# A change to a kernel

A Trainium2 kernel in Tile. Each change is traced through the code before it is run; then its result is given, and at the end why.

## The inputs

From the reference program:

~~~python
D_MODEL = 1024
BATCH = 1
SEQ = 256
DEPTH = 2
GRID_W = 64
CTX_LEN = 256
WIN_H = 8
WIN_W = 16
HD_A = 64
H_A = D_MODEL // 2 // HD_A
H_B = 4
DV_B = D_MODEL // 2 // H_B
DK_B = DV_B // 2
MLSTM_CHUNK = 64
HD_C = 128
H_C = D_MODEL // HD_C
KV_C = max(H_C // 4, 1)
Q_BLOCK = 128
ROPE_THETA = 10000.0
N_EXPERTS = 16
N_GROUPS = 4
EXP_PER_GROUP = N_EXPERTS // N_GROUPS
TOP_K = 2
D_FF_EXPERT = D_MODEL // 2
N_EVEN = (DEPTH + 1) // 2
N_ODD = DEPTH // 2
D_MIX = H_A * HD_A + H_B * DV_B
SIZES_EVEN = (H_A * HD_A, H_A * HD_A, H_A * HD_A,
              H_B * DK_B, H_B * DK_B, H_B * DV_B, H_B * DV_B, 4 * H_B)
D_IN_EVEN = sum(SIZES_EVEN)
SIZES_ODD = (H_C * HD_C, KV_C * HD_C, KV_C * HD_C)
D_IN_ODD = sum(SIZES_ODD)
EPS = 1e-6
NEG_BIG = -1e30
N_HEADS = 8
HEAD_DIM = 128
N_KV_HEADS = 2
ROPE_FRACTION_DIV = 4
ROPE_THETA_2 = 500000.0
IDX_HEADS = 8
IDX_DIM = 64
TOPK_MAX = 256
CONF_WIDTH = D_MODEL
CONF_KERNEL = 31
SC_WIDTH = D_MODEL
SC_KERNEL = 3
FFN_DIM = 2816
def setup_inputs(seed=0):
    out = dict(first_inputs(seed))
    for name, value in second_inputs(seed + 1).items():
        if name != "x":
            out[name + "_2"] = value
    return out
def setup_inputs(seed=0):
    import zlib
    import numpy as np
    out = dict(_drawn_inputs(seed))
    spreads = {}
    factors = {'na_q_norm_g': 8.0,
     'na_k_norm_g': 7.615,
     'na_rpb': 8.0,
     'gqa_q_norm_g': 5.25,
     'gqa_k_norm_g': 5.199,
     'q_norm_g_2': 5.98,
     'k_norm_g_2': 5.862,
     'conf_conv_b_2': 4.98,
     'conf_ln_b_2': 8.0,
     'ffn_conv_b_2': 4.958}
    for name, (base, spread) in spreads.items():
        noise = np.random.default_rng([zlib.crc32(name.encode()), seed]).standard_normal(out[name].shape)
        drawn = base * np.exp(spread * noise) if base else spread * noise
        out[name] = __import__('jax').numpy.asarray(drawn.astype(out[name].dtype))
    for name, factor in factors.items():
        out[name] = (out[name] * factor).astype(out[name].dtype)
    return out
~~~

## The kernel

This version passes the check below. Parts that the changes do not touch are left out, as marked.

~~~python
from contextlib import ExitStack
import numpy as np
import concourse.bass as bass
import concourse.tile as tile
from concourse import mybir
F32 = mybir.dt.float32
F32R = mybir.dt.float32r
BF = mybir.dt.bfloat16
I32 = mybir.dt.int32
AF = mybir.ActivationFunctionType
ALU = mybir.AluOpType
AX = mybir.AxisListType
PSUM = bass.MemoryType.PSUM
P = 128
D = 1024
KD = D // P
EPS = 1e-6
BIG = 1e30
PICKED = -3.0e38
class Core:
    def __init__(self, tc, ctx, ins):
        self.tc, self.nc, self.ins = tc, tc.nc, ins
        nc = self.nc
        pool = lambda name, bufs, **kw: ctx.enter_context(tc.tile_pool(name=name, bufs=bufs, **kw))
        self.between = None
        self.tmp_pool = lambda name: tc.tile_pool(name=name, bufs=1, reuse_waits="tile")
        self.const = pool("const", 1)
# ... lines 28 to 37 left out
        self.ident = c.tile([P, P], F32, name="ident")
        nc.sync.dma_start(self.ident, ins["c_ident"])
        self.identb = c.tile([P, P], BF, name="identb")
        nc.vector.tensor_copy(self.identb, self.ident)
        self.ones = c.tile([P, P], F32, name="ones")
        nc.gpsimd.memset(self.ones, 1.0)
        self.mhalf = c.tile([P, 64], F32, name="mhalf")
        nc.gpsimd.memset(self.mhalf, -0.5)
    def h_tiles(self, T):
        return tuple(self.hpool.tile([P, KD, T], F32R, name=n, tag=n) for n in ("hh", "hl"))
    def acc(self, name="acc"):
        return self.acc_p.tile([P, 512], F32, name=name, tag="acc")
    def ps(self, name="ps"):
        return self.ps_p.tile([P, 512], F32, name=name, tag="ps")
    def raw(self, more=None):
        self.turn = (self.turn + 1) % (self.RAW + (self.MORE if more else 0))
        if self.turn < self.RAW:
            return self.raw_p.tile([P, 2, 512], F32, name="raw", tag="raw")
        return more.tile([P, 2, 512], F32, name="rawm", tag="rawm", bufs=self.MORE)
    def load(self, src, n):
        raw = self.raw()
        self.nc.sync.dma_start(raw[:, :, :n], src.rearrange("(k p) n -> p k n", p=P))
        return raw
    def split_w(self, raw, n=512):
        nc = self.nc
        h = self.wh_p.tile([P, 2, 512], F32R, name="wh", tag="wh")
        l = self.wl_p.tile([P, 2, 512], F32R, name="wl", tag="wl")
        with self.tc.high_priority():
            nc.scalar.copy(h[:, :, :n], raw[:, :, :n])
            nc.vector.tensor_tensor(l[:, :, :n], raw[:, :, :n], h[:, :, :n], op=ALU.subtract)
        return h, l
    def chunks(self, w, n, raws=None):
        for k in range(0, w.shape[0] // P, 2):
            raw = raws.pop(0) if raws else self.load(w[k * P:(k + 2) * P, :], n)
            yield (k, *self.split_w(raw, n))
            if self.between:
                self.between()
    def mm3(self, out, a, b, start, stop):
        nc = self.nc
        nc.tensor.matmul(out, a[0], b[0], start=start, stop=False, skip_group_check=True)
        nc.tensor.matmul(out, a[0], b[1], start=False, stop=False, skip_group_check=True)
        nc.tensor.matmul(out, a[1], b[0], start=False, stop=stop, skip_group_check=True)
    def lin_tok(self, x, w, n, tiles, outs, raws=None):
        nk = w.shape[0] // P
        for k0, h, l in self.chunks(w, n, raws):
            for t, out in zip(tiles, outs):
                for k in range(2):
                    a = [v[:, k0 + k, t * P:(t + 1) * P] for v in x]
                    self.mm3(out, a, (h[:, k, :n], l[:, k, :n]), k0 + k == 0, k0 + k == nk - 1)
    def lin_feat(self, x, w, n, T, out, t0=0, raws=None):
        nk = w.shape[0] // P
        for k0, h, l in self.chunks(w, n, raws):
            for j in range(n // P):
                o, first = out(j)
                for k in range(2):
                    a = (h[:, k, j * P:(j + 1) * P], l[:, k, j * P:(j + 1) * P])
                    b = [v[:, k0 + k, t0:t0 + T] for v in x]
                    self.mm3(o, a, b, first and k0 + k == 0, k0 + k == nk - 1)
    def lin_feat2(self, x, w, n, raws=None):
        banks = [self.acc().rearrange("p (j t) -> p j t", j=2) for _ in range(n // 256)]
        self.lin_feat(x, w, n, 256, lambda j: (banks[j // 2][:, j % 2, :], j % 2 == 0), raws=raws)
        return banks
    def split(self, h, l, src, scale=None):
        nc = self.nc
        if scale is None:
            nc.scalar.copy(h, src)
            nc.vector.tensor_tensor(l, src, h, op=ALU.subtract)
        else:
            nc.scalar.activation(h, src, AF.Copy, scale=scale)
            nc.vector.scalar_tensor_tensor(l, src, scale, h, op0=ALU.mult, op1=ALU.subtract)
    def transpose(self, out, in_):
        n = in_.partition_size() if hasattr(in_, "partition_size") else in_.shape[0]
        self.nc.tensor.transpose(out, in_, self.ident[:n, :n])
    def rsqrt_small(self, out, ms, n):
        self.nc.gpsimd.tensor_tensor(out, ms, self.mhalf[:, :n], op=ALU.pow)
class Stats:
    def __init__(self, c):
        self.c = c
        self.tot = c.st_p.tile([P, 512], F32, name="tot", tag="st")
        self.fresh = True
        self.left = {}
    def add(self, i, x):
        c, nc = self.c, self.c.nc
        _, n, w = x.shape
        sq = c.const.tile([P, 512], F32, name="sq", tag="sq", bufs=3)
# ... lines 123 to 131 left out
    def rstd(self, i, n=1):
        c, nc = self.c, self.c.nc
        assert not any(self.left[i + j] for j in range(2 * n))
        r = c.const.tile([P, 4], F32, name="rstd", tag="rstd", bufs=2)
# ... lines 136 to 145 left out
NQ, NKV, NI = 1024, 256, 584
O_KV = NQ
O_I = NQ + 2 * NKV
O_A = O_I + NI
O_C = O_A + 2048
O_G = O_C + 3072
FF = 2816
NF = FF // P
TAPS = 31
def cols2():
    at, n = {}, 0
    for name, w in (("n1", 8), ("cw", 8 * TAPS), ("cb", 8), ("lg", 8), ("lb", 8), ("sw", 24), ("n2", 8),
                    ("fw", 3 * 2 * NF), ("fb", 2 * NF)):
        at[name] = (n, w)
        n += w
    return at, n
def block2_layer(c, L, x, w, st):
    nc, tc = c.nc, c.tc
    T = 256
    at, ncol = cols2()
    split = at["n2"][0]
    def tmp(shape=(P, 2, T), name="t2"):
        return s.tile(list(shape), F32, name=name, tag="t2", bufs=6)
    def tma(shape=(P, 2, T), name="ta"):
        return s.tile(list(shape), F32, name=name, tag="ta", bufs=7)
    def norm_split(gname, st):
        hh = s.tile([P, KD, T], F32R, name="hh")
        hl = s.tile([P, KD, T], F32R, name="hl")
        r = st.rstd(0)[0]
        for k in range(KD):
            t = s.tile([P, T], F32, name="nt", tag="nt", bufs=3)
            nc.vector.scalar_tensor_tensor(t, x[:, k, :], g(gname, k), r, op0=ALU.mult, op1=ALU.mult)
            c.split(hh[:, k, :], hl[:, k, :], t)
        return hh, hl
    with ExitStack() as ctx:
        s = ctx.enter_context(c.tmp_pool(name=f"b2_{L}"))
        col = s.tile([P, split], F32, name="col")
        nc.sync.dma_start(col, w["cols"][:, :split])
        g = lambda name, i: col[:, at[name][0] + i:at[name][0] + i + 1]
        gqk = s.tile([P, 2, P], F32, name="gqk")
        nc.sync.dma_start(gqk, w["qkg"])
        h = norm_split("n1", st)
        W = w["w_in"]
        cw2 = s.tile([P, 8 * TAPS], F32, name="cw2")
        nc.vector.tensor_scalar(cw2, col[:, at["cw"][0]:at["cw"][0] + 8 * TAPS], 0.5, None, op0=ALU.mult)
        conf = s.tile([P, 8, T], F32, name="conf")
        aps = []
        def conv_in(j):
# ... lines 194 to 200 left out
            for b in range(2):
                tg = tmp()
                nc.scalar.activation(tg, ga[b], AF.Tanh, scale=0.5)
                ap = s.tile([P, 2, T + TAPS - 1], F32, name="ap", tag="ap", bufs=4)
# ... lines 205 to 208 left out
        qk = s.tile([P, 2, 10, P], F32, name="qk")
        v = s.tile([P, 2, 256], F32, name="v")
        ix = s.tile([P, 2, NI], F32, name="ix")
        ms = s.tile([P, 2, 10], F32, name="ms")
        rs = s.tile([P, 2, 10], F32, name="rs")
        def qk_heads(ps, t, h0, n, gi):
            sq = tma((P, 4, P))
            pv = ps[:, :n * P].rearrange("p (h d) -> p h d", d=P)
            nc.scalar.activation(sq[:, :n, :], pv, AF.Square)
            m = ms[:, t, h0:h0 + n]
            nc.vector.tensor_reduce(m, sq[:, :n, :], axis=AX.X, op=ALU.add)
            nc.vector.tensor_scalar(m, m, 1.0 / P, EPS, op0=ALU.mult, op1=ALU.add)
            c.rsqrt_small(rs[:, t, h0:h0 + n], m, n)
            for i in range(n):
                nc.vector.scalar_tensor_tensor(qk[:, t, h0 + i, :], pv[:, i, :], rs[:, t, h0 + i:h0 + i + 1],
                                               gqk[:, gi, :], op0=ALU.mult, op1=ALU.mult)
# ... lines 225 to 239 left out
        for (xv, nh, half, off) in ((ix[:, :, :576].rearrange("p t (h d) -> p t h d", d=64), 9, 8, 64),
# ... lines 241 to 243 left out
            for t in range(2):
                ta, tb = tma((P, 10, 32)), tma((P, 10, 32))
                bc = lambda a: a.unsqueeze(1).to_broadcast((P, nh, a.shape[-1]))
                xr = xv[:, t, :nh, :2 * half]
                A, B = ta[:, :nh, :2 * half], tb[:, :nh, :2 * half]
# ... lines 249 to 252 left out
        iw = s.tile([P, 2, 8], F32, name="iw")
        nc.vector.tensor_scalar(iw, ix[:, :, 576:584], 8.0 ** -0.5 * 64.0 ** -0.5, None, op0=ALU.mult)
        iqT = s.tile([P, 4, T], F32, name="iqT")
        ikT = s.tile([P, T], F32, name="ikT")
# ... lines 257 to 267 left out
        maskb = s.tile([P, 2, T], BF, name="maskb")
        for t in range(2):
            n = (t + 1) * P
            sc = s.tile([P, T], F32, name="sc", tag="sc", bufs=1)
            for hd in range(8):
# ... lines 273 to 278 left out
                nc.vector.scalar_tensor_tensor(sc[:, :n], rel[:, :n], iw[:, t, hd:hd + 1],
                                               c.caus[:, t, :n] if hd == 0 else sc[:, :n],
                                               op0=ALU.mult, op1=ALU.add)
            top = s.tile([P, 8], F32, name="top", tag="top", bufs=2)
            for r in range(8):
                nc.vector.max(top, sc[:, :n])
                nc.vector.match_replace(sc[:, :n], top, sc[:, :n], PICKED)
            nc.vector.tensor_scalar(sc[:, :n], sc[:, :n], PICKED, BIG, op0=ALU.is_equal, op1=ALU.mult)
            nc.vector.scalar_tensor_tensor(maskb[:, t, :n], sc[:, :n], -BIG, c.caus[:, t, :n],
                                           op0=ALU.add, op1=ALU.add)
        qT = s.tile([P, 8, T], F32, name="qT")
        kT = s.tile([P, 2, T], F32, name="kT")
        for t in range(2):
            for j in range(3):
                ps = c.ps()
                n = 4 if j < 2 else 2
                for i in range(n):
                    c.transpose(ps[:, i * P:(i + 1) * P], qk[:, t, 4 * j + i, :])
                dst = qT[:, 4 * j:4 * j + 4, t * P:(t + 1) * P] if j < 2 else kT[:, :, t * P:(t + 1) * P]
                nc.scalar.copy(dst, ps[:, :n * P].rearrange("p (i q) -> p i q", q=P))
        scale = P ** -0.5
        for t in range(2):
            n = (t + 1) * P
            for hp in range(4):
# ... lines 303 to 308 left out
                mx = s.tile([P, 2], F32, name="mx", tag="mx", bufs=2)
                nc.vector.tensor_reduce(mx, ps[:, :, :n], axis=AX.X, op=ALU.max)
                nc.vector.tensor_scalar(mx, mx, -scale, None, op0=ALU.mult)
                sm = s.tile([P, 2], F32, name="sm", tag="sm", bufs=2)
# ... lines 313 to 332 left out
        sch = s.tile([P, 8, T], F32R, name="sch", tag="bh")
        scl = s.tile([P, 8, T], F32R, name="scl", tag="bl")
        for j in range(2):
# ... lines 336 to 343 left out
            for b in range(2):
                cx = s.tile([P, 2, T + 2], F32, name="cx", tag="cx", bufs=1)
# ... lines 346 to 357 left out
        mg = s.tile([P, 8, T], F32, name="mg")
        def gates(i):
            out = []
            for j in range(2):
                c0 = O_G + i * 1024 + j * 512
                ba = c.lin_feat2(h, W[:, c0:c0 + 512], 512)
                gt = s.tile([P, 4, T], F32, name="gt", tag="gt", bufs=2)
                for b in range(2):
                    nc.scalar.activation(gt[:, 2 * b:2 * b + 2, :], ba[b], AF.Tanh, scale=0.5)
                out.append(gt)
            return out
        def branch(gt, xs, wt, first):
            for j in range(2):
                ba = c.lin_feat2(xs, wt[:, j * 512:(j + 1) * 512], 512)
                for b in range(2):
                    k = 4 * j + 2 * b
                    gk = gt[j][:, 2 * b:2 * b + 2, :]
                    if first:
                        nc.vector.scalar_tensor_tensor(mg[:, k:k + 2, :], gk, 1.0, ba[b], op0=ALU.add, op1=ALU.mult)
                    else:
                        t_ = tmp()
                        nc.vector.scalar_tensor_tensor(t_, gk, 1.0, ba[b], op0=ALU.add, op1=ALU.mult)
                        nc.vector.tensor_tensor(mg[:, k:k + 2, :], mg[:, k:k + 2, :], t_, op=ALU.add)
        gt = gates(2)
        branch(gt, (sch, scl), w["w_sc_out"], True)
        oh = s.tile([P, 8, T], F32R, name="oh", tag="bh")
        ol = s.tile([P, 8, T], F32R, name="ol", tag="bl")
# ... lines 385 to 388 left out
        for k in range(8):
            y = conf[:, k, :]
            for tap in range(TAPS):
                wv = cw2[:, k * TAPS + tap:k * TAPS + tap + 1]
                src = aps[k // 2][:, k % 2, tap:tap + T]
                if tap == 0:
                    nc.scalar.activation(y, src, AF.Identity, bias=g("cb", k), scale=wv)
                else:
                    nc.vector.scalar_tensor_tensor(y, src, wv, y, op0=ALU.mult, op1=ALU.add)
        tot = c.ps("tot")
        for k in range(KD):
            nc.tensor.matmul(tot[:, :T], c.ones, conf[:, k, :], start=k == 0, stop=k == KD - 1)
        mu = s.tile([P, T], F32, name="mu", tag="nt", bufs=3)
# ... lines 402 to 408 left out
        ch = s.tile([P, 8, T], F32R, name="ch", tag="bh")
        cl = s.tile([P, 8, T], F32R, name="cl", tag="bl")
        for k in range(KD):
            t_ = s.tile([P, T], F32, name="nt", tag="nt", bufs=3)
# ... lines 413 to 418 left out
        mh = s.tile([P, 8, T], F32R, name="mh", tag="bh")
        ml = s.tile([P, 8, T], F32R, name="ml", tag="bl")
        for k in range(0, KD, 2):
            c.split(mh[:, k:k + 2, :], ml[:, k:k + 2, :], mg[:, k:k + 2, :], scale=0.5)
        st = Stats(c)
# ... lines 424 to 429 left out
    with ExitStack() as ctx:
        s = ctx.enter_context(c.tmp_pool(name=f"f2_{L}"))
        col = s.tile([P, ncol - split], F32, name="col")
        nc.sync.dma_start(col, w["cols"][:, split:])
        g = lambda name, i: col[:, at[name][0] - split + i:at[name][0] - split + i + 1]
        h = norm_split("n2", st)
        fh = s.tile([P, NF, T], F32R, name="fh")
        fl = s.tile([P, NF, T], F32R, name="fl")
        def conv(ps, dst, f0):
            u = s.tile([P, 2, T + 2], F32, name="u", tag="u", bufs=2)
            nc.gpsimd.memset(u[:, :, :2], 0.0)
            nc.scalar.copy(u[:, :, 2:], ps)
            for i in range(2):
                f = f0 + i
                nc.scalar.activation(dst[:, i, :], ps[:, i, :], AF.Identity, bias=g("fb", f), scale=g("fw", 3 * f + 2))
                for tap in (1, 0):
                    nc.vector.scalar_tensor_tensor(dst[:, i, :], u[:, i, tap:tap + T], g("fw", 3 * f + tap),
                                                   dst[:, i, :], op0=ALU.mult, op1=ALU.add)
        for j0 in range(0, NF, 4):
            n = min(4, NF - j0) * P
            c0 = j0 * P
            gs = []
            ba = c.lin_feat2(h, w["w_up"][:, c0:c0 + n], n)
            for b in range(n // 256):
                t_ = s.tile([P, 2, T], F32, name="ga", tag="ga", bufs=4)
# ... lines 455 to 457 left out
            for b in range(n // 256):
                va = s.tile([P, 2, T], F32, name="va", tag="va", bufs=2)
                conv(ba[b], va, NF + j0 + 2 * b)
                th = s.tile([P, 2, T], F32, name="fth", tag="fth", bufs=2)
# ... lines 462 to 464 left out
                c.split(fh[:, k:k + 2, :], fl[:, k:k + 2, :], th)
        st = Stats(c) if L == 0 else None
        for j in range(2):
            ba = c.lin_feat2((fh, fl), w["w_down"][:, j * 512:(j + 1) * 512], 512)
# ... lines 469 to 474 left out
def block2_consts(c, pool):
    nc = c.nc
    c.rope2 = pool.tile([P, 2, 96], F32, name="rope2")
    nc.sync.dma_start(c.rope2, c.ins["c_rope2"])
    c.caus = pool.tile([P, 2, 256], F32, name="caus")
    nc.sync.dma_start(c.caus, c.ins["c_caus"])
def to_feature_major(c, xt, x, st, i0):
    nc = c.nc
    for t in range(2):
        for j in range(2):
            ps = c.ps()
            for i in range(4):
                c.transpose(ps[:, i * P:(i + 1) * P], xt[:, t, (4 * j + i) * P:(4 * j + i + 1) * P])
            xv = x[:, 4 * j:4 * j + 4, t * P:(t + 1) * P]
            nc.vector.tensor_copy(xv, ps.rearrange("p (i q) -> p i q", q=P))
            st.add(i0 + t, xv)
def to_token_major(c, pool, x, t0, dst):
    nc = c.nc
    for t in range(2):
        xt = pool.tile([P, D], F32, name="xt", tag="xt", bufs=3)
        for j in range(2):
            ps = c.ps()
            for i in range(4):
                c.transpose(ps[:, i * P:(i + 1) * P], x[:, 4 * j + i, t0 + t * P:t0 + (t + 1) * P])
            nc.vector.tensor_copy(xt[:, 4 * j * P:(4 * j + 4) * P], ps)
        nc.sync.dma_start(dst[t * P:(t + 1) * P, :], xt)
E_IN = 3088
NEG_START = -3.0e38
def silu_cols(c):
    nc = c.nc
    cs = c.b1.tile([P, KD, 32], F32, name="cs")
    nc.gpsimd.memset(cs, 0.0)
    cv = c.b1.tile([P, KD, 2], F32, name="cv")
    nc.sync.dma_start(cv, c.ins["c_both"])
    th = c.b1.tile([P, KD, 2], F32, name="cth")
    nc.scalar.activation(th, cv, AF.Tanh, scale=0.5)
    nc.vector.tensor_scalar(th, th, 0.5, 0.5, op0=ALU.mult, op1=ALU.add)
    nc.vector.tensor_tensor(cs[:, :, :2], th, cv, op=ALU.mult)
    c.cs = cs
class Mods:
    def __init__(self, c, L):
        self.c, self.L = c, L
        self.m = c.b1.tile([P, 48, 2], F32, name=f"mod{L}")
        self.b = c.b1.tile([P, 48], F32, name=f"adab{L}")
        c.nc.sync.dma_start(self.b, c.ins[f"adab_{L}"])
    def part(self, sc, bank, slots=()):
        c, nc = self.c, self.c.nc
        w = c.ins["ada_w"][self.L]
        o = bank()
        for k in range(KD):
            src = w[k * P:(k + 1) * P, sc * 2048:(sc + 1) * 2048].rearrange("p (g n) -> p g n", g=4)
            raw = slots[k] if k in slots else [c.raw(), c.raw()]
            for a in range(2):
                nc.sync.dma_start(raw[a], src[:, 2 * a:2 * a + 2, :])
            for g in range(4):
                nc.tensor.matmul(o[32 * g:32 * g + 32, :], c.cs[:, k, :], raw[g // 2][:, g % 2, :], start=k == 0,
                                 stop=k == KD - 1, skip_group_check=True)
            if k < KD - 1:
                yield
        row = c.const.tile([P, 512], F32, name="adarow", tag="sq", bufs=3)
        nc.scalar.copy(row, o)
        pt = c.ps("adat")
        for j in range(4):
            c.transpose(pt[:, j * P:(j + 1) * P], row[:, j * P:(j + 1) * P])
        src = pt.rearrange("p (j g r) -> p g j r", g=4, r=32)[:, :, :, 0:2]
        dst = self.m[:, 16 * sc:16 * sc + 16, :].rearrange("p (g j) r -> p g j r", g=4)
        bias = self.b[:, 16 * sc:16 * sc + 16].rearrange("p (g j) -> p g j", g=4)
        for r in range(2):
            nc.vector.tensor_tensor(dst[:, :, :, r], src[:, :, :, r], bias, op=ALU.add)
        yield
    def col(self, i, k, r):
        return self.m[:, 8 * i + k, r:r + 1]
    def scale(self, name, i, gain):
        nc = self.c.nc
        a = self.c.b1.tile([P, KD, 2], F32, name=f"{name}{self.L}")
        for r in range(2):
            nc.vector.scalar_tensor_tensor(a[:, :, r], self.m[:, 8 * i:8 * i + 8, r], 1.0, gain,
                                           op0=ALU.add, op1=ALU.mult)
        return a
def modulate(c, s, segs, A, mods, shift, put):
    for k in range(KD):
        for i, (x, r, rstd) in enumerate(segs):
            t = s.tile([P, 256], F32, name="nt", tag="nt", bufs=3)
            c.nc.vector.scalar_tensor_tensor(t, x[:, k, :], A[:, k, r:r + 1], rstd, op0=ALU.mult, op1=ALU.mult)
            put(i, k, t, mods.col(shift, k, r))
def modulate_split(c, s, segs, A, mods, h):
    nc = c.nc
    def put(i, k, t, b):
        hv, lv = (v[:, k, 256 * i:256 * i + 256] for v in h)
        nc.scalar.activation(hv, t, AF.Identity, bias=b)
        nc.vector.scalar_tensor_tensor(lv, t, b, hv, op0=ALU.add, op1=ALU.subtract)
    modulate(c, s, segs, A, mods, 0, put)
def modulate_normed(c, s, segs, A, mods, h):
    nc = c.nc
    for k, (xn, r, t0) in ((k, seg) for k in range(KD) for seg in segs):
        hv, lv = (v[:, k, t0:t0 + 256] for v in h)
        a, b = A[:, k, r:r + 1], mods.col(0, k, r)
        nc.scalar.activation(hv, xn[:, k, :], AF.Identity, bias=b, scale=a)
        t = s.tile([P, 256], F32, name="nt", tag="nt", bufs=2)
        nc.vector.tensor_scalar(t, xn[:, k, :], a, b, op0=ALU.mult, op1=ALU.add)
        nc.vector.tensor_tensor(lv, t, hv, op=ALU.subtract)
def softmax_rows(c, s, pr, ps, n, scale):
    nc = c.nc
    mx = s.tile([P, 1], F32, name="mx", tag="mx", bufs=4)
    nc.vector.tensor_reduce(mx, ps[:, :n], axis=AX.X, op=ALU.max, negate=True)
    if scale != 1.0:
        nc.vector.tensor_scalar(mx, mx, scale, None, op0=ALU.mult)
    sm = s.tile([P, 1], F32, name="sm", tag="sm", bufs=4)
    nc.scalar.activation(pr[:, :n], ps[:, :n], AF.Exp, bias=mx, scale=scale, accum_out=sm)
    nc.vector.reciprocal(sm, sm)
    nc.vector.tensor_scalar(pr[:, :n], pr[:, :n], sm, None, op0=ALU.mult)
def even_mixer(c, s, h, xl, xc, mods, ada):
    nc, ins = c.nc, c.ins
    W = ins["even_w_in"]
    c.between = lambda: ada(1, 24)
    t4 = lambda shape, name="t4": s.tile(list(shape), F32, name=name, tag="t4", bufs=3)
    t2 = lambda shape, name="t2": s.tile(list(shape), F32, name=name, tag="t2", bufs=7)
    cst = s.tile([P, 4], F32, name="ecst")
    nc.sync.dma_start(cst, ins["e_cols"])
    gqs = s.tile([P, 1], F32, name="gqs")
    nc.vector.tensor_scalar(gqs, cst[:, 0:1], 0.125, None, op0=ALU.mult)
    tri = s.tile([P, 2, P], F32, name="tri")
    nc.sync.dma_start(tri, ins["c_tri"])
    rev = s.tile([P, P], F32, name="rev")
    nc.sync.dma_start(rev, ins["c_rev"])
    mqk = s.tile([P, 4, 512], F32, name="mqk", tag="mqk")
    banks = [c.acc() for _ in range(4)]
    c.lin_feat(h, W[:, 1536:2048], 512, 512, lambda j: (banks[j], True))
    for j in range(4):
        nc.scalar.activation(mqk[:, j, :], banks[j], AF.Copy, scale=0.125 if j < 2 else 1.0)
    wg = t4((P, KD, P))
    nc.sync.dma_start(wg, ins["e_wg"])
    wgh, wgl = (s.tile([P, KD, P], F32R, name=n, tag="t4", bufs=3) for n in ("wgh", "wgl"))
# ... lines 608 to 611 left out
    G = t2((P, 512))
# ... lines 613 to 626 left out
    R = 64
# ... lines 628 to 632 left out
    nc.scalar.activation(e1, e1, AF.Ln, bias=c.ones[:R, 0:1])
    nc.vector.scalar_tensor_tensor(fr, fr, 0.0, e1, op0=ALU.min, op1=ALU.subtract)
    F = t2((P, 512))[:R]
    nc.gpsimd.memset(e1, 1.0)
# ... lines 637 to 640 left out
    M = t2((P, 512))[:R]
    nc.vector.tensor_tensor_scan(M, u, u, NEG_START, op0=ALU.max, op1=ALU.max)
    nc.vector.tensor_scalar(nM, M, -1.0, None, op0=ALU.mult)
    nc.vector.tensor_tensor(F, F, M, op=ALU.add)
    nc.scalar.activation(em, F, AF.Exp, scale=-1.0)
    gq = s.tile([P, 4, 3, 8], F32, name="gq")
# ... lines 647 to 656 left out
    nMr = s.tile([8, 512], F32, name="nMr")
# ... lines 658 to 661 left out
    mv = s.tile([P, 4, 4, 129], F32, name="mv", tag="mv")
# ... lines 663 to 667 left out
    qaT = s.tile([P, 4, 512], F32, name="qaT", tag="qaT")
    kaT = s.tile([P, 4, 512], F32, name="kaT", tag="kaT")
    def put(dst, qn, gain):
        for t in range(4):
            ps = c.ps()
            for j in range(4):
                c.transpose(ps[:, j * P:(j + 1) * P], qn[t][:, 2 * j:2 * j + 2, :].rearrange("p a d -> p (a d)"))
            nc.scalar.activation(dst[:, :, t * P:(t + 1) * P], ps.rearrange("p (j q) -> p j q", q=P), AF.Copy, scale=gain)
    late = None
    for dst, c0, gain in ((qaT, 0, gqs), (kaT, 512, cst[:, 1:2])):
# ... lines 678 to 682 left out
        for t in range(4):
# ... lines 684 to 687 left out
            m = s.tile([P, 8], F32, name="ms", tag="ms", bufs=4)
# ... lines 689 to 694 left out
    va = s.tile([P, 4, 512], F32, name="va", tag="va")
# ... lines 696 to 700 left out
    hm = s.tile([P, 4, 4, P], F32, name="hm", tag="hm")
    for hd in range(4):
        ada(2, 24)
# ... lines 704 to 710 left out
        PT = {}
        for jt in range(4):
            i0 = 0 if jt < 2 else 256
            S = c.acc()
            nc.tensor.matmul(S[:, i0:], kT[:, jt * P:(jt + 1) * P], qT[:, i0:], start=True, stop=True)
            for d in range(2):
                if d == 0:
                    rest = [(jt * P + P, 512)] if jt < 3 else []
                else:
                    rest = {0: [(256, 512)], 1: [(0, P), (256, 512)], 2: [], 3: [(256, 384)]}[jt]
                E = t2((P, 512))
# ... lines 722 to 727 left out
                pt = s.tile([P, 512 - i0], F32, name="PT", tag=f"PT{i0}", bufs=4)
# ... lines 729 to 732 left out
        for it in range(4):
            num = c.acc()
            for d in range(2):
                js = need[d][it]
                for j in js:
                    p0 = it * P - (0 if j < 2 else 256)
                    nc.tensor.matmul(num[:, 129 * d:129 * d + 129], PT[d, j][:, p0:p0 + P], mv[:, j, hd, :],
                                     start=j == js[0], stop=j == js[-1])
            nv = num[:, :258].rearrange("p (d v) -> p d v", d=2)
            dn = s.tile([P, 2], F32, name="dn", tag="dn", bufs=4)
            nc.vector.scalar_tensor_tensor(dn, nv[:, :, 128], -1.0, gq[:, it, 2, hd:hd + 5:4], op0=ALU.mult,
                                           op1=ALU.max)
            nc.vector.tensor_tensor(dn, dn, nv[:, :, 128], op=ALU.max)
            nc.vector.reciprocal(dn, dn)
            hv = hm[:, it, hd, :]
            nc.vector.tensor_scalar(hv, nv[:, 0, 0:128], dn[:, 0:1], None, op0=ALU.mult)
            nc.vector.scalar_tensor_tensor(hv, nv[:, 1, 0:128], dn[:, 1:2], hv, op0=ALU.mult, op1=ALU.add)
    mo = s.tile([P, 4, 512], F32, name="mo", tag="mqk")
# ... lines 751 to 757 left out
    for t in range(4):
        sq = t2((P, 4, P))
        nc.scalar.activation(sq, hm[:, t], AF.Square)
        m = s.tile([P, 4], F32, name="ms", tag="ms", bufs=4)
        nc.vector.tensor_reduce(m, sq, axis=AX.X, op=ALU.add)
# ... lines 763 to 775 left out
    for hp in range(4):
        ada(1, 24)
        for seg in (1, 0):
            nk = 4 if seg else 2
            po = c.ps()
            for i in range(2):
# ... lines 782 to 805 left out
            c.split(cat[0][:, hp, t0:t0 + 256], cat[1][:, hp, t0:t0 + 256], po[:, :256])
    c.between = None
    ada(24, 24)
    st = Stats(c)
    for j in range(2):
        banks = [c.acc() for _ in range(4)]
        c.lin_feat(cat, ins["even_w_out"][:, j * 512:(j + 1) * 512], 512, 512, lambda i: (banks[i], True))
        for i in range(4):
            k = 4 * j + i
# ... lines 815 to 819 left out
NE, FE = 16, 512
def first_max(nc, s, v, iota, name):
    shp = list(v.shape)
    n = shp[2]
    mx = s.tile(shp[:2], F32, name=name + "x")
    nc.vector.tensor_reduce(mx, v, axis=AX.X, op=ALU.max)
    cand = s.tile(shp, F32, name=name)
    nc.vector.tensor_tensor(cand, v, mx.unsqueeze(2).to_broadcast(shp), op=ALU.is_equal)
    nc.vector.scalar_tensor_tensor(cand, cand, -100.0, iota[:, :n].unsqueeze(1).to_broadcast(shp), op0=ALU.mult,
                                   op1=ALU.add)
    mn = s.tile(shp[:2], F32, name=name + "m")
    nc.vector.tensor_reduce(mn, cand, axis=AX.X, op=ALU.min)
    return cand, mn
def rest_of_experts(c, s, L, segs, mods, hd, oh, wk, pk, overi, yd, nt):
    nc, tc, ins = c.nc, c.tc, c.ins
    T = nt * P
    w1, w3, w2 = (ins[n][L] for n in ("exp_w1", "exp_w3", "exp_w2"))
    rest_d = c.dram.tile([NE, T], F32, name=f"rest{L}")
    flag = nc.values_load(overi[0:1, 0:1], min_val=0, max_val=1)
    with tc.If(flag > 0):
        zero = s.tile([P, D], F32, name="zero", tag="xt", bufs=3)
# ... lines 841 to 843 left out
        rest = s.tile([P, nt, NE], F32, name="rest")
        part = s.tile([P, nt, NE], F32, name="restp")
        w = s.tile([P, 2, nt], F32, name="restw")
        nc.vector.tensor_scalar(w, pk, float(P), None, op0=ALU.is_ge)
        nc.vector.tensor_tensor(w, wk, w, op=ALU.mult)
        for k in range(2):
            nc.vector.tensor_tensor(part if k else rest, oh[:, k], w[:, k].unsqueeze(2).to_broadcast((P, nt, NE)),
                                    op=ALU.mult)
        nc.vector.tensor_tensor(rest, rest, part, op=ALU.add)
# ... lines 853 to 855 left out
        rr = s.tile([NE, T], F32, name="restr")
        nc.vector.tensor_copy(rr, ps[:NE, :T])
        nc.sync.dma_start(rest_d[:, :], rr)
        with tc.For_i(0, NE, 1) as e:
            wc = s.tile([P, nt], F32, name="restc")
            nc.sync.dma_start(wc, rest_d[bass.ds(e, 1), :].rearrange("o (t p) -> p (o t)", p=P))
            for t in range(nt):
                row = s.tile([P, D], F32, name="resth", tag="xt", bufs=3)
                nc.sync.dma_start(row, hd[t * P:(t + 1) * P, :])
                hT = s.tile([P, KD, P], F32, name="resthT", tag="xt", bufs=3)
# ... lines 866 to 871 left out
                for o, w in ((a, w1), (b, w3)):
                    for k in range(KD):
                        wt = s.tile([P, FE], F32, name="restm", tag="mtf", bufs=2)
                        nc.sync.dma_start(wt, w[bass.ds(e, 1), :, :].rearrange("o (p k) n -> k p (o n)", k=KD)[k])
                        nc.tensor.matmul(o, hT[:, k, :], wt, start=k == 0, stop=k == KD - 1)
                f = s.tile([P, FE], F32, name="restf", tag="xt", bufs=3)
# ... lines 878 to 883 left out
                fT = s.tile([P, 4, P], F32, name="restt", tag="xt", bufs=3)
# ... lines 885 to 887 left out
                for j in range(2):
                    o = c.acc()
                    for k in range(4):
                        wt = s.tile([P, FE], F32, name="restm", tag="mtf", bufs=2)
# ... lines 892 to 894 left out
                    y = s.tile([P, FE], F32, name="resty", tag="xt", bufs=3)
# ... lines 896 to 903 left out
def moe(c, s, L, segs, mods, A, st):
    nc, tc, ins = c.nc, c.tc, c.ins
    T = 256 * len(segs)
# ... lines 907 to 909 left out
    for i in range(3):
        xg = s.tile([P, D], F32, name=f"xg{i}")
        nc.gpsimd.memset(xg, 0.0)
        xgs.append(xg)
    rw = s.tile([P, KD, 32], F32, name="rw")
    nc.sync.dma_start(rw, ins["m_rw"])
    mc = s.tile([P, 3 * NE + 12 + 2 * P], F32, name="mc")
# ... lines 917 to 919 left out
    slot = mc[:, 2 * NE + 12:2 * NE + 12 + P]
    ub = s.tile([P, P], BF, name="ub")
    nc.vector.tensor_copy(ub, mc[:, 2 * NE + 12 + P:2 * NE + 12 + 2 * P])
    pick = mc[:, 2 * NE + 12 + 2 * P:]
    ob = s.tile([P, P], BF, name="ob")
    nc.gpsimd.memset(ob, 1.0)
    hh = [s.tile([P, 2, T], F32, name="hT", tag="rawm", bufs=c.MORE) for _ in range(4)]
    hT = lambda k, cols: hh[k // 2][:, k % 2, cols]
    part = c.acc()
    rstds = st.rstd(0, len(segs))
    def put(i, k, u, b):
        cols = slice(256 * i, 256 * i + 256)
        nc.scalar.activation(hT(k, cols), u, AF.Identity, bias=b)
        g = 32 * (k % 4)
        nc.tensor.matmul(part[g:g + 32, cols], rw[:, k, :], hT(k, cols), start=k < 4 and i == 0, stop=k >= 4,
                         skip_group_check=True)
    modulate(c, s, [(x, r, rstds[i]) for i, (x, r) in enumerate(segs)], A, mods, 3, put)
    sg = s.tile([P, T], F32, name="sg", tag="mtf", bufs=2)
# ... lines 938 to 942 left out
    small = lambda n, *w, dt=F32: s.tile([P, *w, nt, NE], dt, name=n)
    sc, sl = small("sc"), small("sl")
    nc.scalar.activation(sc, lg[:, :nt * NE].rearrange("p (t e) -> p t e", e=NE), AF.Tanh, scale=0.5)
    hd = c.dram.tile([T, D], F32, name=f"hd{L}")
    yd = c.dram.tile([2 * T, D], F32, name=f"yd{L}")
    for t in range(nt):
        xt = s.tile([P, D], F32, name="xt", tag="xt", bufs=3)
# ... lines 950 to 959 left out
    hi = s.tile([P, nt * 4, 2], F32, name="hi")
    nc.vector.tensor_tensor(hi, pr[:, :, :, 0], pr[:, :, :, 1], op=ALU.max)
    two = s.tile([P, nt * 4, 2], F32, name="two")
    nc.vector.tensor_tensor(two, pr[:, :, :, 0], pr[:, :, :, 1], op=ALU.add)
    gs, g2 = (s.tile([P, nt * 4], F32, name=n) for n in ("gs", "g2"))
    nc.vector.tensor_tensor(gs, hi[:, :, 0], hi[:, :, 1], op=ALU.add)
    nc.vector.tensor_tensor(g2, two[:, :, 0], two[:, :, 1], op=ALU.max)
    nc.vector.tensor_tensor(gs, gs, g2, op=ALU.max)
    cand, mn = first_max(nc, s, gs.rearrange("p (t g) -> p t g", g=4), iota, "fg")
    nc.vector.tensor_tensor(cand, cand, mn.unsqueeze(2).to_broadcast((P, nt, 4)), op=ALU.not_equal)
# ... lines 970 to 972 left out
    oh = small("oh", 2)
    flat = lambda a: a.rearrange("p t e -> p (t e)")
    for k in range(2):
        cand, mn = first_max(nc, s, sl, iota, f"fe{k}")
# ... lines 977 to 979 left out
    both = s.tile([P, nt, NE], BF, name="both")
    nc.vector.tensor_tensor(both, oh[:, 0], oh[:, 1], op=ALU.add)
    pp = c.ps()
    for t in range(nt + 1):
        for j in range(min(t + 1, nt)):
            nc.tensor.matmul(pp[:, t * NE:(t + 1) * NE], ub if j == t else ob, both[:, j, :], start=j == 0,
                             stop=j == min(t, nt - 1), skip_group_check=True)
    shp = (P, 2, nt, NE)
    rk = s.tile([P, 2, nt, 2, NE], F32R, name="rk")
# ... lines 989 to 993 left out
    pk = s.tile([P, 2, nt], F32, name="pk")
    nc.vector.tensor_reduce(pk, tp, axis=AX.X, op=ALU.add)
    po = c.ps()
    sbs = s.tile([P, 2 * nt, P], F32R, name="slotb", tag="xt", bufs=3)
# ... lines 998 to 1004 left out
    idx = s.tile([P, 2 * NE], I32, name="idx")
    none = s.tile([P, 2 * NE], F32, name="none")
    nc.vector.tensor_scalar(none, po[:, :2 * NE], 0.0, float(1 << 20), op0=ALU.is_equal, op1=ALU.mult)
    nc.vector.scalar_tensor_tensor(idx, po[:, :2 * NE], -1.0, none, op0=ALU.add, op1=ALU.add)
    over = s.tile([P, 2], F32, name="over")
    nc.vector.tensor_reduce(over[:, 0:1], pp[:, nt * NE:(nt + 1) * NE], axis=AX.X, op=ALU.max)
    nc.vector.tensor_scalar(over[:, 1:2], over[:, 0:1], float(P), None, op0=ALU.is_gt)
    overi = s.tile([1, 1], I32, name="overi")
# ... lines 1013 to 1015 left out
    wk = s.tile([P, 2, nt], F32, name="wk")
    nc.vector.tensor_reduce(wk, ws, axis=AX.X, op=ALU.add)
    den = s.tile([P, nt], F32, name="den")
# ... lines 1019 to 1029 left out
    wsl = s.tile([P, NE], F32, name="wsl")
    nc.vector.tensor_copy(wsl, pw[:, :NE])
    def part(w, k):
        raw = c.raw(s)
        v = raw if w.shape[-1] == 512 else raw.rearrange("p a n -> p (a n)").unsqueeze(1)
        nc.sync.dma_start(v, w.rearrange("(p k a) n -> k p a n", k=4, p=P)[k])
        return raw
    parts = lambda w: [lambda k=k: part(w, k) for k in range(4)]
    queue = []
    for e in range(NE + 1):
# ... lines 1040 to 1043 left out
    ready = [queue.pop(0)() for _ in range(c.RAW + c.MORE)]
    take = lambda: ready.pop(0) if ready else queue.pop(0)()
    rest_of_experts(c, s, L, segs, mods, hd, oh, wk, pk, overi, yd, nt)
    def gather(e):
        nc.gpsimd.indirect_dma_start(out=xgs[e % 3], out_offset=None, in_=hd[:, :],
                                     in_offset=bass.IndirectOffsetOnAxis(ap=idx[:, e:e + 1], axis=0),
                                     bounds_check=T - 1, oob_is_err=False)
    def tokens(e):
        xg = xgs[e % 3]
        xh = s.tile([P, KD, P], F32R, name="xh")
        xl = s.tile([P, KD, P], F32R, name="xl")
        for j in range(2):
            ps = c.ps()
            for i in range(4):
                c.transpose(ps[:, i * P:(i + 1) * P], xg[:, (4 * j + i) * P:(4 * j + i + 1) * P])
            c.split(xh[:, 4 * j:4 * j + 4, :], xl[:, 4 * j:4 * j + 4, :], ps.rearrange("p (i q) -> p i q", q=P))
        if e + 2 < NE:
            gather(e + 2)
        return xh, xl
    def up(e, x, last):
# ... lines 1064 to 1068 left out
        th = s.tile([P, FE], F32, name="mth")
        nc.scalar.activation(th, a, AF.Tanh, scale=0.5)
        nc.vector.scalar_tensor_tensor(th, th, 1.0, a, op0=ALU.add, op1=ALU.mult)
        f = s.tile([P, FE], F32, name="mtf", tag="mtf", bufs=2)
        q = lambda a: a.rearrange("t (p i) -> t p i", i=4)
        nc.vector.tensor_tensor(f.rearrange("t (i p) -> t p i", i=4), q(th), q(b), op=ALU.mult)
        return f, last
    def features(th):
        fh = s.tile([P, 4, P], F32R, name="fh")
        fl = s.tile([P, 4, P], F32R, name="fl")
        ps = c.ps()
        for i in range(4):
            c.transpose(ps[:, i * P:(i + 1) * P], th[:, i * P:(i + 1) * P])
        c.split(fh, fl, ps.rearrange("p (i q) -> p i q", q=P), scale=0.5)
        return fh, fl
    def down(e, fh, fl):
        y = s.tile([P, D], F32, name="ye", tag="xt", bufs=3)
        o = [c.acc(), c.acc()]
        for k in range(4):
            wh, wl = c.split_w(take())
            for j in range(2):
                c.mm3(o[j], (fh[:, k, :], fl[:, k, :]), (wh[:, j, :], wl[:, j, :]), k == 0, k == 3)
        for j in range(2):
            nc.scalar.activation(y[:, j * 512:(j + 1) * 512], o[j], AF.Copy, scale=wsl[:, e:e + 1])
        nc.gpsimd.indirect_dma_start(out=yd[:, :], out_offset=bass.IndirectOffsetOnAxis(
            ap=idx[:, NE + e:NE + e + 1], axis=0), in_=y, in_offset=None, bounds_check=2 * T - 1, oob_is_err=False)
# ... lines 1095 to 1104 left out
    st = Stats(c)
    rows = yd.rearrange("(t p k) d -> t p k d", p=P, k=2)
    def onto(t, j, ps):
        x, r = segs[t // 2]
        t0 = (t % 2) * P
        for i in range(4):
            k = 4 * j + i
            nc.vector.scalar_tensor_tensor(x[:, k, t0:t0 + P], ps[:, i * P:(i + 1) * P], mods.col(5, k, r),
                                           x[:, k, t0:t0 + P], op0=ALU.mult, op1=ALU.add)
        st.add(t, x[:, 4 * j:4 * j + 4, t0:t0 + P])
    todo = None
    for t in range(nt):
        g = []
        for k in range(2):
            g.append(s.tile([P, D], F32, name="yg", tag="rawm", bufs=c.MORE))
# ... lines 1120 to 1131 left out
def odd_mixer(c, s, h, xl, mods, ada):
    nc, ins = c.nc, c.ins
    W = ins["odd_w_in"]
    t2 = lambda shape, name="t2": s.tile(list(shape), F32, name=name, tag="t2", bufs=6)
    t4 = lambda shape, name="t4": s.tile(list(shape), F32, name=name, tag="t4", bufs=3)
    gqk = s.tile([P, 2, P], F32, name="ogqk")
    nc.sync.dma_start(gqk, ins["o_gqk"])
    rope = s.tile([P, 2, 256], F32, name="rope2d")
    nc.sync.dma_start(rope, ins["c_rope1"])
    qk = s.tile([P, 2, 8, P], F32, name="oq")
    kk = s.tile([P, 4, 2, P], F32, name="ok")
    v = s.tile([P, 4, 256], F32, name="ov")
    def heads(pv, n, gain, dst):
        sq = t2((P, 4, P))
        nc.scalar.activation(sq[:, :n, :], pv, AF.Square)
        m = s.tile([P, 4], F32, name="ms", tag="ms", bufs=4)
        nc.vector.tensor_reduce(m[:, :n], sq[:, :n, :], axis=AX.X, op=ALU.add)
        nc.vector.tensor_scalar(m[:, :n], m[:, :n], 1.0 / P, EPS, op0=ALU.mult, op1=ALU.add)
        c.rsqrt_small(m[:, :n], m[:, :n], n)
        for i in range(n):
            nc.vector.scalar_tensor_tensor(dst[:, i, :], pv[:, i, :], m[:, i:i + 1], gain, op0=ALU.mult, op1=ALU.mult)
    def rotate(x, t, n):
        A, B = t2((P, 4, P)), t2((P, 4, P))
        bc = lambda a: a.unsqueeze(1).to_broadcast((P, n, a.shape[-1]))
        nc.vector.tensor_tensor(A[:, :n], x, bc(rope[:, t, 0:P]), op=ALU.mult)
        nc.vector.tensor_tensor(B[:, :n, 0::2], x[:, :, 1::2], bc(rope[:, t, P:2 * P:2]), op=ALU.mult)
        nc.vector.tensor_tensor(B[:, :n, 1::2], x[:, :, 0::2], bc(rope[:, t, P + 1:2 * P:2]), op=ALU.mult)
        nc.vector.tensor_tensor(x, A[:, :n], B[:, :n], op=ALU.add)
    c.between = lambda: ada(1, 40)
    kT = s.tile([P, 2, 512], F32, name="okT")
# ... lines 1162 to 1172 left out
    qT = s.tile([P, 8, 256], F32, name="oqT")
# ... lines 1174 to 1184 left out
    cat = tuple(s.tile([P, KD, 256], F32R, name=n) for n in ("och", "ocl"))
    c.between = None
    for hd in range(8):
        ada(1, 40)
# ... lines 1189 to 1204 left out
    st = Stats(c)
# ... lines 1206 to 1213 left out
def rope_half(n, rot, theta):
    inv = np.power(np.float32(theta), -np.arange(0, rot, 2, dtype=np.float32) / np.float32(rot)).astype(np.float32)
    ang = np.arange(n, dtype=np.float32)[:, None] * inv[None, :]
    return np.cos(ang).astype(np.float32), np.sin(ang).astype(np.float32)
def tok(a):
    return np.ascontiguousarray(a.reshape(-1, P, a.shape[-1]).transpose(1, 0, 2))
def shape_constants():
    out = {"c_ident": np.eye(P, dtype=np.float32)}
    c1, s1 = rope_half(256, 32, 500000.0)
    c2, s2 = rope_half(256, 16, 500000.0)
    out["c_rope2"] = tok(np.concatenate([c1, c1, -s1, s1, c2, c2, -s2, s2], axis=1))
    q = np.arange(256)
    out["c_caus"] = tok(np.where(q[None, :] <= q[:, None], 0.0, -BIG).astype(np.float32))
    return out
def chan(a):
    a = np.asarray(a)
    C = a.shape[-1]
    a = a.reshape(-1, C // P, P)
    return np.ascontiguousarray(a.transpose(2, 1, 0)).reshape(P, -1)
def layout2(inp, L):
    v = lambda n: np.asarray(inp[n + "_2"])[L]
    cols = np.concatenate([chan(v("norm1_g")), chan(v("conf_conv_w")), chan(v("conf_conv_b")), chan(v("conf_ln_g")),
                           chan(v("conf_ln_b")), chan(v("sc_conv_w")), chan(v("norm2_g")), chan(v("ffn_conv_w")),
                           chan(v("ffn_conv_b"))], axis=1)
    qkg = np.broadcast_to(np.stack([v("q_norm_g"), v("k_norm_g")])[None], (P, 2, P))
    return {"cols": np.ascontiguousarray(cols), "qkg": np.ascontiguousarray(qkg)}
W2 = ("w_in", "w_attn_out", "w_conf_out", "w_sc_out", "w_o", "w_up", "w_down")
def layout1(inp):
    v = lambda n: np.asarray(inp[n])
    out = {}
    out["c_both"] = np.ascontiguousarray(np.stack([v("c")[0], v("c_ctx")]).reshape(2, KD, P).transpose(2, 1, 0))
# ... lines 1245 to 1254 left out
    out["e_wg"] = np.ascontiguousarray(wg.reshape(KD, P, P).transpose(1, 0, 2))
    two = lambda a: np.concatenate([a, a])
    out["e_cols"] = np.ascontiguousarray(np.stack([two(v("na_q_norm_g")[0]), two(v("na_k_norm_g")[0]), gb,
                                                   np.zeros(P, np.float32)], axis=1))
# ... lines 1259 to 1273 left out
    pick = np.tile(np.eye(32, NE, dtype=np.float32), (4, 1))
# ... lines 1275 to 1281 left out
def constants1():
    inv = np.power(np.float32(10000.0), -np.arange(32, dtype=np.float32) / np.float32(32)).astype(np.float32)
    tk = np.arange(256)
    ang = np.concatenate([(tk // 64).astype(np.float32)[:, None] * inv, (tk % 64).astype(np.float32)[:, None] * inv], axis=1)
    co, si = np.cos(ang).astype(np.float32), np.sin(ang).astype(np.float32)
    pairs = lambda a, b: np.stack([a, b], axis=2).reshape(256, P)
    rope = tok(np.concatenate([pairs(co, co), pairs(-si, si)], axis=1))
    i = np.arange(P)
    fwd = np.where(i[None, :] >= i[:, None], 0.0, -BIG)
    out = {"c_rope1": rope, "c_tri": np.ascontiguousarray(np.stack([fwd, fwd.T], axis=1).astype(np.float32)),
           "c_rev": np.ascontiguousarray(np.eye(P, dtype=np.float32)[::-1])}
    return out
BIG_W = ("x", "ctx", "ada_w", "even_w_in", "even_w_out", "odd_w_in", "odd_w_out", "exp_w1", "exp_w3", "exp_w2")
SINGLE = ("x", "ctx", "even_w_in", "even_w_out", "odd_w_in", "odd_w_out")
def program(tc, ins, out):
    nc = tc.nc
    with ExitStack() as ctx:
        c = Core(tc, ctx, ins)
        xl = c.act.tile([P, KD, 256], F32, name="xl")
        with ExitStack() as b1:
            c.b1 = b1.enter_context(c.tmp_pool(name="b1"))
            xc = c.b1.tile([P, KD, 256], F32, name="xc")
            with c.tmp_pool(name="even") as s:
                xt = []
                for n, tag in (("ctx", "hm"), ("x", "va")):
                    xt.append(s.tile([P, 2, D], F32, name="xt", tag=tag))
# ... lines 1308 to 1310 left out
                for L in range(2):
                    g = c.b1.tile([P, 16], F32, name=f"gains{L}")
# ... lines 1313 to 1320 left out
                for i, n in enumerate(("qaT", "kaT", "hm", "va")):
                    place = s.tile([P, 4, 512], F32, name="adaw", tag=n)
# ... lines 1323 to 1327 left out
                for i, x in enumerate((xc, xl)):
                    r = st.rstd(2 * i)[0]
                    xn.append(s.tile([P, KD, 256], F32, name=f"xn{i}", tag=("mqk", "mv")[i]))
# ... lines 1331 to 1334 left out
                A = mods[0].scale("A", 1, gains[0][:, 0:8])
                h = c.h_tiles(512)
                modulate_normed(c, s, ((xn[0], 1, 0), (xn[1], 0, 256)), A, mods[0], h)
                bank = lambda: c.st_p.tile([P, 512], F32, name="ada", tag="st")
                later = (None for m, i in ((0, 1), (0, 2), (1, 0), (1, 1), (1, 2)) for _ in mods[m].part(i, bank))
                done = [0]
                def ada(n, upto):
                    n = min(n, upto - done[0])
                    done[0] += n
                    for _ in range(n):
                        next(later)
                st = even_mixer(c, s, h, xl, xc, mods[0], ada)
            A = mods[0].scale("B", 4, gains[0][:, 8:16])
            with c.tmp_pool(name="moe0") as s:
                st = moe(c, s, 0, [(xc, 1), (xl, 0)], mods[0], A, st)
            A = mods[1].scale("A", 1, gains[1][:, 0:8])
            with c.tmp_pool(name="odd") as s:
# ... lines 1352 to 1354 left out
                modulate_split(c, s, ((xc, 1, rstds[0]), (xl, 0, rstds[1])), A, mods[1], h)
                st = odd_mixer(c, s, h, xl, mods[1], ada)
            A = mods[1].scale("B", 4, gains[1][:, 8:16])
            with c.tmp_pool(name="moe1") as s:
# ... lines 1359 to 1366 left out
def host_arrays(inputs):
    arrays = {}
    for n in BIG_W:
        a = np.asarray(inputs[n])
        arrays[n] = a[0] if n in SINGLE else a
    for n in W2:
        arrays[n] = np.asarray(inputs[n + "_2"])
# ... lines 1374 to 1380 left out
def kernel(**inputs):
    import concourse.bacc as bacc
    from concourse.bass_utils import run_bass_kernel_spmd
    nc = bacc.Bacc("TRN2", target_bir_lowering=False, num_devices=1)
    arrays = host_arrays(inputs)
    ins = {n: nc.dram_tensor(f"in_{n}", a.shape, mybir.dt.from_np(a.dtype), kind="ExternalInput").ap()
           for n, a in arrays.items()}
    out = nc.dram_tensor("out", (256, D), F32, kind="ExternalOutput").ap()
    with tile.TileContext(nc) as tc:
        program(tc, ins, out)
    r = run_bass_kernel_spmd(nc, [{f"in_{n}": a for n, a in arrays.items()}], core_ids=[0])
    return np.asarray(r.results[0]["out"]).reshape(1, 256, D)
~~~

## The check

Each version is built for the chip and then run in the instruction-level simulator with its race detector on. The run must end, and the outputs must be finite and agree with the reference within bounds. A version can fail by a data race, a semaphore race, a deadlock, NaN or inf, wrong values, a read of memory that it has not written, or a refusal by the build. The simulator fills memory that was never written with NaN and refuses most reads of bytes that still belong to an earlier tile. Tile gives a tile its slot at its first write; tiles of one tag take their slots in the order in which the code first writes them, while other ready work may be reordered; a deadlock over slots is found when the kernel is built. The race detector takes semaphore waits and drains, with what follows from them, as order. Queue order serves between TensorE's matmuls and transposes, except in the row-tile case below; on another engine it does not order a compute instruction's write after an earlier compute instruction's read, whatever the distance. It also counts as data races, when nothing orders them, two engines on one PSUM bank and 32-partition quadrant, reads included; two matmuls from different row tiles of one tiling mode into one bank and quadrant; and two Pool instructions in which different Q7 cores both read or both write the same 16 partitions, the cores being counted from each operand's start partition. A wait on an engine's compute instruction covers its earlier compute instructions. Most reads of SBUF or PSUM bytes last written under another tensor's name are refused, padding included.

## Change 1, to the kernel above

~~~diff
--- before.py
+++ after.py
@@ -586,7 +586,7 @@
 def even_mixer(c, s, h, xl, xc, mods, ada):
     nc, ins = c.nc, c.ins
     W = ins["even_w_in"]
-    c.between = lambda: ada(1, 24)
+    c.between = lambda: ada(1, 40)
     t4 = lambda shape, name="t4": s.tile(list(shape), F32, name=name, tag="t4", bufs=3)
     t2 = lambda shape, name="t2": s.tile(list(shape), F32, name=name, tag="t2", bufs=7)
     cst = s.tile([P, 4], F32, name="ecst")
@@ -700,7 +700,7 @@
         nc.scalar.copy(va[:, t, :], banks[t])
     hm = s.tile([P, 4, 4, P], F32, name="hm", tag="hm")
     for hd in range(4):
-        ada(2, 24)
+        ada(2, 40)
         r0 = 64 * (hd % 2)
         qT, kT = mqk[r0:r0 + 64, hd // 2, :], mqk[r0:r0 + 64, 2 + hd // 2, :]
         nb = []
@@ -774,7 +774,7 @@
         c.split(cat[0][:, 4:8, t * P:(t + 1) * P], cat[1][:, 4:8, t * P:(t + 1) * P],
                 ps.rearrange("p (j q) -> p j q", q=P), scale=0.5)
     for hp in range(4):
-        ada(1, 24)
+        ada(1, 40)
         for seg in (1, 0):
             nk = 4 if seg else 2
             po = c.ps()
@@ -805,7 +805,7 @@
             t0 = 256 * seg
             c.split(cat[0][:, hp, t0:t0 + 256], cat[1][:, hp, t0:t0 + 256], po[:, :256])
     c.between = None
-    ada(24, 24)
+    ada(40, 32)
     st = Stats(c)
     for j in range(2):
         banks = [c.acc() for _ in range(4)]
@@ -1339,7 +1339,7 @@
                 later = (None for m, i in ((0, 1), (0, 2), (1, 0), (1, 1), (1, 2)) for _ in mods[m].part(i, bank))
                 done = [0]
                 def ada(n, upto):
-                    n = min(n, upto - done[0])
+                    n = max(0, min(n, upto - done[0]))
                     done[0] += n
                     for _ in range(n):
                         next(later)
~~~

### Trace

1. Hunks in order.
   - `c.between` in `even_mixer` goes from `ada(1, 24)` to `ada(1, 40)`: one generator step per weight chunk, touching PSUM tag "st", raw slots and the "sq" tag.
   - The `hd` loop goes to `ada(2, 40)`.
   - The `hp` loop goes to `ada(1, 40)`.
   - The closing `ada(24, 24)` becomes `ada(40, 32)`.
   - In `program`, `n` is clamped at zero from below.

2. Steps in the generator. `part` runs `for k in range(KD)` with `if k < KD - 1: yield`, giving 7 yields, then one last `yield` after the bias adds. That is 8 steps per part, and five parts give 40. Steps 1-8 are (0,1), 9-16 (0,2), 17-24 (1,0), 25-32 (1,1) and 33-40 (1,2). The bank `o = bank()` is first written at a part's first step and last read by `nc.scalar.copy(row, o)` in its eighth. The old cap of 24 ended exactly on a part boundary.

3. Calls inside `even_mixer`. `chunks` walks `range(0, 8, 2)`, so each 512-column projection makes 4 calls to `between`. `E_IN = 3088` is six 512-column groups plus 16 gate columns, and the gates go through `wg`. The groups are mqk at 1536, q at 0, k at 512, and those for va, mv and mo. Several of these calls are partly left out, but the widths fix the count at 24. The `hd` loop adds 4 × 2 = 8 and the `hp` loop adds 4, for a total of 36.

4. Values of `done`. First trip: min(1, 40-0) = 1. Middle: after the 24 chunk calls and the `hd` loop, 32 whatever their interleaving. The `hp` loop takes it to 33, 34, 35, 36. Then `ada(40, 32)`: min(40, 32-36) = -4, clamped to 0, so `done` stays 36. The iterator is not overrun, since 36 < 40.

5. State at that point. Does 36 fall on a boundary? It does not: 36 = 32 + 4. Part (1,2) has issued k = 0..3 with `start=k == 0` and is suspended. Its `o` is a live tile of tag "st" in `c.st_p`. The matmuls for k = 4..7 and the ScalarE copy are traced only when `ada` is called again, in `odd_mixer`.

6. What wants that tag meanwhile? Directly after comes `st = Stats(c)`, whose constructor has `c.st_p.tile([P, 512], F32, name="tot", tag="st")`. Its matmuls are written in `even_mixer`'s output loop. `moe` then reads `st.rstd(0, len(segs))` and makes another `Stats(c)`, still before `odd_mixer`. A slot for `tot` therefore has to exist beside the open `o`.

7. How many slots has "st"? The `st_p` line is in `__init__`, left out. The printed use shows only one tile of the tag needed at a time in the passing code: each `Stats` is consumed by `rstd` before the next bank, and parts ended at 24. PSUM has 8 banks by the Trainium skill's PSUM page. `even_mixer` holds four `acc` banks together while `ada` calls `c.ps("adat")`, so four accumulators, some `ps` banks and a small "st" share eight. One slot fits this design, though the printed lines do not prove it.

8. With one slot, `tot`'s first write waits for the release of `o`. The release needs the copy at step 40. The raw tiles for k = 4..7 depend only on `ada_w`, and their matmuls also on `c.cs` and the open `o`, so could the scheduler hoist them? They stand in `odd_mixer`, behind `moe`, which depends on `rstd` of this `tot`, but their place in the code alone does not hold them. Tag order for raw slots puts them behind the expert loads. The cycle is tot, moe, odd steps, o, tot.

9. With two slots, `o` would hold one and the `Stats` tiles would alternate through the other. Accumulation would survive, since nothing else uses its bank, and `odd_mixer` would finish 37-40.

10. Other consumers. `mods[0].scale("B", 4, ...)` reads columns 32-39, from part (0,2), done at 16. `mods[1].scale("A", 1, ...)` reads 8-15, from (1,0), done at 24. Columns 16-47 of `mods[1]` are written to distinct ranges of `self.m` in b1, which outlives both mixers. Values hold.

11. Raw rotation. `raw()` steps `turn` modulo 2 kinds of pool; in `moe`, RAW+MORE consecutive calls visit each residue once whatever the starting phase. Each suspended step has already consumed its raw tiles, so none stays held across the suspension.

12. Weighing. Data, shapes and operands are unchanged; the one new condition is a PSUM "st" tile kept open from step 33 of the generator across `Stats` in `even_mixer` and `moe`. If the pool has one slot, the build should find a slot deadlock. The unseen buffer count is the remaining doubt.

Verdict before the run: it deadlocks (chance of passing: 21 in 100).

### Result

The version deadlocked.

~~~text
DeadlockException: Deadlock detected!
Tile sq_2977 (needed by I-2978, InstActivation from kernel.py::124) is waiting for a slot of tag 'sq' (without tag= or offset=, a tile's tag is its name) of pool 'const' (bufs=3); all of that tag's slots are held by sq_2962, sq_2967, sq_2972.
Tile tot_2836 (needed by I-2964, InstMatmult from kernel.py::128) is waiting for a slot of tag 'st' of pool 'st' (bufs=1); all of that tag's slots are held by ada_2235.
Tile wh_4109 (needed by I-4111, InstTensorCopy from kernel.py::66) is waiting for a slot of tag 'wh' (without tag= or offset=, a tile's tag is its name) of pool 'wh' (bufs=3); all of that tag's slots are held by wh_4079, wh_4089, wh_4099.
Tile raw_4403 (needed by I-4404, InstDMACopy from kernel.py::1035) is waiting for a slot of tag 'raw' (without tag= or offset=, a tile's tag is its name) of pool 'raw' (bufs=8); all of that tag's slots are held by raw_3458, raw_3460, raw_3462, raw_3464, raw_3498, raw_4397, raw_4399, raw_4401.
If the tiles on a line above must be live at the same time, raise bufs= for their tag or give some of them another tag.
  line 1389, in kernel: with tile.TileContext(nc) as tc:
~~~

## Trying a fix

Steps 5 and 8 found it: `ada_2235` is the bank of part (1,2), left open at 36, and `tot_2836` waits for the only "st" slot (bufs=1). The sq, wh and raw lines queue behind it. The caps of 40 must end on boundary 32.

~~~diff
--- before.py
+++ after.py
@@ -587,5 +587,5 @@
     nc, ins = c.nc, c.ins
     W = ins["even_w_in"]
-    c.between = lambda: ada(1, 40)
+    c.between = lambda: ada(1, 32)
     t4 = lambda shape, name="t4": s.tile(list(shape), F32, name=name, tag="t4", bufs=3)
     t2 = lambda shape, name="t2": s.tile(list(shape), F32, name=name, tag="t2", bufs=7)
@@ -701,5 +701,5 @@
     hm = s.tile([P, 4, 4, P], F32, name="hm", tag="hm")
     for hd in range(4):
-        ada(2, 40)
+        ada(2, 32)
         r0 = 64 * (hd % 2)
         qT, kT = mqk[r0:r0 + 64, hd // 2, :], mqk[r0:r0 + 64, 2 + hd // 2, :]
@@ -775,5 +775,5 @@
                 ps.rearrange("p (j q) -> p j q", q=P), scale=0.5)
     for hp in range(4):
-        ada(1, 40)
+        ada(1, 32)
         for seg in (1, 0):
             nk = 4 if seg else 2
~~~

No call in `even_mixer` can pass 32, and `ada(40, 32)` tops up to it, so part (1,1) is closed and its bank released before `Stats(c)`. `odd_mixer` keeps 8 steps for part (1,2), and its projections and 8 heads likely offer enough calls. The new risk is part (1,1) closing beside the last projection's banks, as earlier parts already did. A hidden second slot fault remains possible but unlikely. Chance of passing: 90 in 100.

The patched version passed the check.

The pass confirms that stopping `even_mixer` at 32 clears the slot deadlock; it was not run on a chip. It does not confirm the count of 36, because `ada(40, 32)` tops up any shortfall. The patch cures the fault for the check. By the count of step 3 it gives up steps 33 to 36 there, leaving part (1,2) to `odd_mixer`. Which of the three lowered caps were needed was not tested. The caps need not end on 32: a closing `ada(40, 40)` would also end on a boundary.

## Why change 1 failed

What decides the case is that a slot stays held until the last reader of its tile. This comes from the message together with the code: the bank taken at the top of `part` is last read by `nc.scalar.copy(row, o)` in the eighth step. For part (1,2) that step comes only in `odd_mixer`, behind the `moe` that needs `tot`. The passing kernel had the same single slot, and its cap of 24, a multiple of eight, closed the bank before `st = Stats(c)`.

On a chip. The build stops while the instructions are being ordered, so no program exists and nothing reaches a chip.

The trace in hindsight. Steps 4 to 6 and 8 decided it. Step 7 inferred one slot with the `st_p` line of `__init__` left out; the message settles that, so the two-slot case of step 9 is not run. Step 3 rested partly on left-out calls, and the patched version passes without proving its sum. Step 8 named the raw order but missed the `sq` and `wh` queues, which the message also reports. Step 11 is false in "modulo 2 kinds of pool": the modulus is `self.RAW + (self.MORE if more else 0)`.

To carry over. When a change alters how many steps of a generator run before another user of its single-slot tag, take the step count modulo the steps per tile at that point, and evaluate the closing drain call with the real count, clamps included.
